# A change to a kernel

A Trainium2 kernel in raw Bass for eight cores. Each change is traced through the code before it is run; then its result is given, and at the end why.

## The inputs

From the reference program:

~~~python
D_MODEL = 1024
BATCH = 1
SEQ = 512
DEPTH = 1
DEC_BATCH = 8
DEC_SEQ = 1
PAST_LEN = 512
PAGE_SIZE = 128
HEAD_DIM = 64
HEADS_PER_GROUP = 4
DIL_GROUPS = ((128, 1), (512, 4), (2048, 16))
N_ATT_GROUPS = len(DIL_GROUPS)
ATT_WIDTH = N_ATT_GROUPS * HEADS_PER_GROUP * HEAD_DIM
ATT_OUT = HEADS_PER_GROUP * HEAD_DIM
QBLOCK = 128
POOL_WINDOWS = (2, 4, 8, 16)
N_POOL_GROUPS = len(POOL_WINDOWS)
POOL_WIDTH = D_MODEL // 2
POOL_GROUP = POOL_WIDTH // N_POOL_GROUPS
POOL_BUF = max(POOL_WINDOWS) - 1
SSM_WIDTH = D_MODEL // 2
SSM_GROUP_CH = 16
SSM_GROUPS = SSM_WIDTH // SSM_GROUP_CH
SSM_STATE = 64
N_BRANCH = 3
IN_COLS = 3 * ATT_WIDTH + POOL_WIDTH + SSM_WIDTH + N_BRANCH * D_MODEL
SPLIT_POINTS = (ATT_WIDTH, 2 * ATT_WIDTH, 3 * ATT_WIDTH,
                3 * ATT_WIDTH + POOL_WIDTH, 3 * ATT_WIDTH + POOL_WIDTH + SSM_WIDTH)
D_FF = ((8 * D_MODEL + 3 * 256 - 1) // (3 * 256)) * 256
ALPHA = (2 * DEPTH) ** 0.25
BETA = (8 * DEPTH) ** -0.25
LN_EPS = 1e-5
~~~

The reference program's inputs, by name, type and shape, before any split over the cores:

~~~text
x_prompt: float32 [1, 512, 1024]
x_sample: float32 [8, 1, 1024]
cache_k_w128: float32 [1, 8, 128, 4, 64]
cache_v_w128: float32 [1, 8, 128, 4, 64]
cache_k_w512: float32 [1, 8, 512, 4, 64]
cache_v_w512: float32 [1, 8, 512, 4, 64]
cache_k_w2048: float32 [1, 8, 512, 4, 64]
cache_v_w2048: float32 [1, 8, 512, 4, 64]
state_pool: float32 [1, 8, 15, 512]
state_ssm_re: float32 [1, 8, 32, 64]
state_ssm_im: float32 [1, 8, 32, 64]
w_in: float32 [1, 1024, 6400]
pool_w: float32 [1, 4, 128, 128]
pool_scale: float32 [1, 512]
ssm_lambda_re: float32 [1, 32, 64]
ssm_lambda_im: float32 [1, 32, 64]
ssm_b_re: float32 [1, 32, 64, 16]
ssm_b_im: float32 [1, 32, 64, 16]
ssm_c_re: float32 [1, 32, 16, 64]
ssm_c_im: float32 [1, 32, 16, 64]
ssm_d: float32 [1, 512]
ssm_log_step: float32 [1, 32]
ssm_w_glu: float32 [1, 512, 512]
w_br_att: float32 [1, 256, 1024]
w_br_pool: float32 [1, 512, 1024]
w_br_ssm: float32 [1, 512, 1024]
w_out: float32 [1, 1024, 1024]
ln1_g: float32 [1, 1024]
ln1_b: float32 [1, 1024]
ffn_w_gate: float32 [1, 1024, 2816]
ffn_w_up: float32 [1, 1024, 2816]
ffn_w_down: float32 [1, 2816, 1024]
ln2_g: float32 [1, 1024]
ln2_b: float32 [1, 1024]
~~~

## The kernel

This version passes the check below. Parts that the changes do not touch are left out, as marked.

~~~python
import math
from contextlib import ExitStack
import numpy as np
import concourse.bass as bass
from concourse import mybir
F32 = mybir.dt.float32
I32 = mybir.dt.int32
ALU = mybir.AluOpType
ACT = mybir.ActivationFunctionType
AX = mybir.AxisListType
P = 128
CORES = 8
D = 1024
SEQ, DEC = 512, 8
KD = D // P
FF = 2816
KF = FF // P
N_GROUPS, HEADS, E = 3, 4, 64
# ... lines 19 to 22 left out
PBUF = 15
MIX = 512
ATT = N_GROUPS * HEADS * E
COL_K, COL_V, COL_POOL, COL_SSM, COL_GATE = ATT, 2 * ATT, 3 * ATT, 3 * ATT + MIX, 3 * ATT + 2 * MIX
CH = 8
OWN = SEQ // CH
T = OWN + 1
# ... lines 30 to 35 left out
BIG = 1e30
ROUND = 1.5 * 2.0 ** 23
SLOPE = [[2.0 ** (-8.0 * (HEADS * g + h + 1) / 12) for h in range(HEADS)] for g in range(N_GROUPS)]
KEYS = SEQ + 2 * OWN + OWN
HALF_COLS, QUART = D // 2, D // 4
WIDE = HALF_COLS + QUART
PAIRS = 16
DKEYS = (P, P, PAST // DILATION[2])
DK = sum(DKEYS)
DCOLS = DK + N_GROUPS
TILES = 4
QUAD = P // TILES
# ... lines 48 to 50 left out
def group_table():
    win = "w_in"
    out = [(f"U{c}", KD, [(win, COL_SSM + P * c)]) for c in range(4)]
    wide = {f"{n}0{h}": [(win, c + P * h)] for n, c in (("K", COL_K), ("V", COL_V)) for h in range(2)}
    out += [("K00", KD, wide["K00"]),
            ("Q", KD, [(win, P * n) for n in range(6)]),
            ("K01", KD, wide["K01"]),
            ("K1", KD, [(win, COL_K + 256 + P * h) for h in range(2)]),
# ... lines 59 to 66 stand in the diff
        out += [(name, k, [(w, P * o) for o in range(4 if name == "GLU" else 8)])]
# ... lines 68 to 76 left out
for _name, _, _ in GROUPS:
    FIRST[_name] = sum(BLOCKS_OF[n] for n in FIRST)
N_BLOCKS = sum(BLOCKS_OF.values())
CHUNK = 16
N_CHUNKS = N_BLOCKS // CHUNK
assert N_BLOCKS % CHUNK == 0
# ... lines 83 to 91 stand in the diff
TAKEN_CHUNK, LAST_TAKEN = {}, {}
_whole = _halves = 0
for _name, _k, _panels in GROUPS:
    if _name in ROWS:
        assert FIRST[_name] % CHUNK == 0 and BLOCKS_OF[_name] % CHUNK == 0
        for _c in range(FIRST[_name] // CHUNK, (FIRST[_name] + BLOCKS_OF[_name]) // CHUNK):
# ... lines 98 to 106 stand in the diff
            for _b in range(_k):
                PANEL_OF_CHUNK[(FIRST[_name] + _j * _k + _b) // CHUNK] = (_whole, _halves)
        PANELS[_name] = (0, _halves) if _name in IN_HALVES else (_whole, 0)
VEC = {}
for _name, _n in (("ln1_g", 8), ("ln1_b", 8), ("ln2_g", 8), ("ln2_b", 8), ("pool_scale", 4), ("ssm_d", 4), ("lam_re", 16),
                  ("lam_im", 16), ("log_step", 16), ("h0_re", 16), ("h0_im", 16), ("rfix", 8)):
    _at = sum(s.stop - s.start for s in VEC.values())
    VEC[_name] = slice(_at, _at + _n)
# ... lines 115 to 130 stand in the diff
    starts = {first: count for first, count in AREAS.values()}
    for i in range(N_CHUNKS):
# ... lines 133 to 142 left out
def build(nc, io):
    ctx = ExitStack()
    with ctx:
        place = [((nc.sbuf_base + 31) // 32) * 32]
        def region(size):
            where = place[0]
            place[0] += (size + 31) // 32 * 32
            return where
        def at(name, shape, dt=F32, offset=None):
            where = region(4 * int(np.prod(shape[1:]))) if offset is None else offset
            return nc.alloc_sbuf_tensor_at(name, shape, dt, offset=where)
# ... lines 154 to 156 left out
            def at(self, name, shape, dt=F32):
                t = at(name, shape, dt, self.start + self.next)
                self.next += (4 * int(np.prod(shape[1:])) + 31) // 32 * 32
                assert self.next <= self.end, (name, self.next)
                return t
# ... lines 162 to 164 left out
            def at(self, name, shape):
                t = at(name, shape, F32, self.next)
                self.next += (4 * int(np.prod(shape[1:])) + 31) // 32 * 32
                assert self.next <= self.end, (name, self.next)
                return t
        ring_slots = [at(f"ring{n}", [P, CHUNK * P]) for n in range(RING0)]
        vec = at("vec", [P, N_VEC])
        ones = at("ones", [P, P])
        small = at("small", [P, 32])
        tg_place = region(4 * 3 * WIDE)
        tg = at("tg", [P, 3, WIDE], F32, tg_place)
        stat = at("stat", [P, 2, 6])
# ... lines 177 to 185 left out
        yp = at("yp", [P, 4, T])
# ... lines 187 to 196 left out
        dbias = at("dbias", [HEADS, DCOLS])
# ... lines 198 to 201 left out
        u_ssm = at("u_ssm", [P, 4, CH, T], F32, ring_area("u", region(4 * 4 * CH * T)))
# ... lines 203 to 206 left out
        early = Area(49312)
        ring_area("early", early.start)
        tail = Over(early.start + 4 * CHUNK * P * AREAS["early"][1], early.start + early.end)
        acc = tail.at("acc", [P, 2, 2 * HALF_COLS])
# ... lines 211 to 220 left out
        ust = [early.at(f"ust{n}", [P, 8, T]) for n in range(4)]
        vsb = early.at("vsb", [P, 4, 2 * T])
        wrot = early.at("wrot", [P, 2, 4, OWN])
        grot = early.at("grot", [P, 2, 4, OWN])
# ... lines 225 to 231 stand in the diff
        ident = at("ident", [P, P])
        q_t = at("q_t", [P, 6, T])
        att = Area(40608)
        k0, v0 = att.at("k0", [P, 2, COLS]), att.at("v0", [P, 2, COLS])
# ... lines 236 to 247 stand in the diff
        vd = att.at("vd", [P, 2, N_GROUPS])
        ptd = att.at("ptd", [P, 3, HEADS])
        late = Over(att.start, att.start + att.end)
        z, wide, m = (late.at(n, [P, WIDE]) for n in ("z", "wide", "m"))
        m_t = late.at("m_t", [P, KD, T])
        xh = late.at("xh", [P, WIDE])
        x1_t = late.at("x1_t", [P, KD, T])
        f_t = late.at("f_t", [P, KF, T])
# ... lines 256 to 259 left out
        ps = ctx.enter_context(nc.psum_tensor("ps", [P, 8, 512], F32))
        sems = {}
        def sem(name):
            if name not in sems:
                sems[name] = ctx.enter_context(nc.semaphore(name))
            return sems[name]
        panel_done, half_done = sem("panel_done"), [sem("half_done0"), sem("half_done1")]
        drained = [sem("drained0"), sem("drained1")]
        tile_done = [sem(f"tile_done{q}") for q in range(TILES)]
        def wait_tiles(engine, n):
            for q in range(TILES):
                engine.wait_ge(tile_done[q], n)
        def wait_panels(engine, count):
            whole, halves = count
            if whole:
                engine.wait_ge(panel_done, whole)
            if halves:
                for g in range(2):
                    engine.wait_ge(half_done[g], halves)
        def wait_group(engine, name):
            if name in ROWS:
# ... lines 281 to 291 stand in the diff
            engine.wait_ge(drained[slot_of(name)], INDEX[name] // 2 + 1)
        def bank(name, n=0):
            if name in PAIR:
                return ps[:, 4 + 2 * slot_of(name) + n, :]
            return ps[:, 2 * slot_of(name) + n, :]
        def narrow(name, panels, width=T, first=0):
# ... lines 298 to 304 left out
        own = x_own[:, :, 1, :]
# ... lines 306 to 312 left out
        def _(sp):
            half = CHUNK * P // 2
            def weights(i):
                turn = users[slots[i]].index(i)
                if turn:
                    before = users[slots[i]][turn - 1]
                    if before in TILED_CHUNK:
                        wait_tiles(sp, TILED_CHUNK[before])
                        if before in TAKEN_CHUNK:
                            sp.wait_ge(sem("taken_done"), TAKEN_CHUNK[before])
                    else:
                        wait_panels(sp, PANEL_OF_CHUNK[before])
                elif i == AREAS["u"][0]:
                    for ct in range(4):
                        sp.wait_ge(sem(f"stacked{ct}"), 16 * 8)
                elif i == AREAS["x"][0]:
                    wait_group(sp, "V01")
                    sp.wait_ge(sem("xbar_done"), 1)
                    sp.wait_ge(sem("own_done"), 2)
                elif i == AREAS["early"][0]:
                    sp.wait_ge(sem("h_done"), 4)
                if i == LATE_CONSTANTS:
                    for t, src in ((g2, "g2"), (b2, "b2")):
                        sp.dma_start(t[:, :], io[src]).then_inc(sem("gb_in"), 16)
                if i < N_CHUNKS - 1:
                    sp.dma_start(ring_slots[slots[i]][:, :], io["stream"][i]).then_inc(sem(f"chunk_in{slots[i]}"), 16)
# ... lines 339 to 349 stand in the diff
                    sp.dma_start(ring_slots[0][:, 0:half], io["stream"][0][:, 0:half]).then_inc(sem("first_in"), 16)
# ... lines 351 to 364 stand in the diff
            sp.wait_ge(sem("y_done"), 2)
            sp.dma_start(io["out_yd"], yout[QUAD - 1::QUAD, HALF_COLS:]).then_inc(sem("y_sent"), 16)
            sp.wait_ge(sem("y_sent"), 32)
        @block.gpsimd
        def _(pool):
            count = [0]
            tt = nc.gpsimd.tensor_tensor
            def link(ins):
                count[0] += 1
                ins.then_inc(sem("pool_seq"), 1)
                pool.wait_ge(sem("pool_seq"), count[0])
# ... lines 376 to 381 stand in the diff
            nc.gpsimd.tensor_copy(own, x[:, :, OWN0:COLS]).then_inc(sem("own_done"), 1)
            nc.gpsimd.tensor_copy(x_own[:, :, 4, :], x[:, :, OWN0:COLS]).then_inc(sem("own_done"), 1)
            pool.wait_ge(sem("ident_in"), 16)
            nc.gpsimd.tensor_scalar(eye2[:, :], ident[:, :], 2.0 * ALPHA, None, ALU.mult).then_inc(sem("eye_done"), 1)
            wait_drained(pool, "V01")
            wait_drained(pool, "KV2")
# ... lines 388 to 403 left out
        def _(pe):
            mm = nc.tensor.matmul
            def tr(out, in_):
                n = in_.partition_size()
                return nc.tensor.transpose(out, in_, ident[0:n, 0:n])
# ... lines 409 to 438 left out
            def gemm(name, blocks, panels):
                if name[0] != "U":
                    start_group(name)
                for j in range(panels):
# ... lines 443 to 458 left out
                    if name == "POOL":
                        c = T * (j % 2) + OWN
                        ins = mm(moves(name, j, 0)[0][1][:, c:c + 1], spool[:, P * j:P * j + P], sel[:, j:j + 1], start=False, stop=True,
                                 skip_group_check=True)
                    if name not in IN_HALVES:
                        ins.then_inc(panel_done, 1)
            def tiled(name):
                if name != "OUT":
                    start_group(name)
                blocks, panels = ROWS[name]
                n = P * panels
                half = n // 2
                dec = QUART
                src = {"BP": yp, "BS": ys, "BA": ya, "OUT": m_t, "DN": f_t}.get(name, x1_t if name[:2] == "FF" else own)
                seeded = name in ("OUT", "DN")
# ... lines 474 to 476 left out
                taken = TAKEN.get(name, 0)
                for i, k in enumerate(order):
                    b = FIRST[name] + i * panels
                    c = b // CHUNK
                    if b % CHUNK == 0:
# ... lines 482 to 509 stand in the diff
                            if used:
                                ins.then_inc(tile_done[q], 1)
                    for s in INSIDE.get((name, i), []):
# ... lines 513 to 523 stand in the diff
                        q = 2 * (k // 4) + g
                        mm(bank(name)[QUAD * q:QUAD * q + QUAD, P * (k % 4):P * (k % 4) + P], src[:, k, QUAD * g:QUAD * g + QUAD], eye2[:, :],
                           start=k % 4 == 0, stop=False, skip_group_check=True)
                for k in range(KD):
                    q = k // 2
# ... lines 529 to 555 stand in the diff
                    pe.wait_ge(sem("ft_done"), i - 1)
# ... lines 557 to 611 left out
                    pe.wait_ge(sem("scored"), hc)
# ... lines 613 to 629 left out
                pe.wait_ge(sem("scored"), 2)
# ... lines 631 to 720 left out
        def _(act):
            A = nc.scalar.activation
            def load(dst, src, name):
                act.dma_start(dst, src).then_inc(sem(name), 16)
# ... lines 725 to 729 left out
            load(bb[:, :, :, :], io["b"], "b_in")
# ... lines 731 to 737 stand in the diff
                    load(same[:, :, :], io["same"], "same_in")
# ... lines 739 to 750 stand in the diff
                if name[0] == "U":
# ... lines 752 to 756 left out
                    A(u_own[:, n, :], bank(name, 1)[:, OWN0 - SPLIT:COLS - SPLIT], ACT.Copy).then_inc(done, 1)
                elif name[:2] in ("K0", "V0"):
                    dst, n = {"K": k0, "V": v0}[name[0]], int(name[-1])
                    A(dst[:, n, 0:SPLIT], bank(name)[:, 0:SPLIT], ACT.Copy)
                    A(dst[:, n, SPLIT:COLS], bank(name, 1)[:, 0:COLS - SPLIT], ACT.Copy).then_inc(done, 1)
                elif name in ("K1", "V1"):
                    A((k1 if name == "K1" else v1)[:, :, :], narrow(name, 2, W1), ACT.Copy).then_inc(done, 1)
                elif name == "KV2":
                    A(k2[:, :, :], narrow(name, 2), ACT.Copy)
                    A(v2[:, :, :], narrow(name, 2, T, 2 * T), ACT.Copy).then_inc(done, 1)
                elif name == "Q":
                    A(q_t[:, :, :], narrow(name, 6), ACT.Copy).then_inc(done, 1)
                elif name == "POOL":
                    both = ps[:, 2 * slot_of(name):2 * slot_of(name) + 2, T:3 * T].rearrange("p b (g t) -> p b g t", g=2)
# ... lines 771 to 777 stand in the diff
            def bt_copy(ct):
                act.wait_ge(sem("bt_turned"), ct + 1)
                if ct:
                    for g in range(2):
                        act.wait_ge(sem(f"v_formed{g}"), ct)
                A(bt[:, :, :, :].rearrange("p n q s -> p n (q s)"), ps[:, 6:8, :], ACT.Copy).then_inc(sem("bt_copied"), 1)
            def v_copy(ct):
# ... lines 785 to 789 left out
            def vtok_copy():
# ... lines 791 to 794 left out
            def exp(hc):
# ... lines 796 to 803 left out
            def decode_exp():
# ... lines 805 to 813 left out
            def ya_copy():
                act.wait_ge(sem("pv_formed"), 2)
                act.wait_ge(sem("kv_sent"), 32)
                A(ya[:, :, :], ps[:, 4, 0:2 * T].rearrange("p (o t) -> p o t", o=2), ACT.Copy).then_inc(sem("ya_done"), 1)
            def gelu():
                act.wait_ge(sem("gel_in"), 1)
                A(gtmp[:, :, :], gtmp[:, :, :], ACT.Tanh, scale=math.sqrt(2 / math.pi)).then_inc(sem("gel_tanh"), 1)
            def std(n):
                A(small[:, 16:17], small[:, 0:1], ACT.Sqrt)
# ... lines 823 to 834 stand in the diff
                        ins = A(x1_t[:, k, 0:OWN], ps[:, c, OWN * h:OWN * h + OWN], ACT.Identity, bias=s, scale=g)
                    ins.then_inc(sem("x1_act"), 1)
            def f_tanh(i):
# ... lines 838 to 841 left out
                src = ff_part(name, 0)
                dst = ft[:, i % 2, 0:src.shape[1] * P].rearrange("p (a c) -> p a c", c=P)
                A(dst, src, ACT.Tanh, scale=0.5).then_inc(sem("f_tanh"), 1)
            def f_copy(i):
# ... lines 846 to 852 left out
                else:
                    A(f_t[:, 4 * i:4 * i + 2, 0:OWN], ps[:, c, 0:P].rearrange("p (h t) -> p h t", h=2), ACT.Copy)
                    A(f_t[:, 4 * i:4 * i + 2, OWN:T], ps[:, c, P:2 * P].rearrange("p (h r) -> p h r", h=2)[:, :, QUAD - 1:QUAD],
                      ACT.Copy).then_inc(sem("ft_done"), 1)
            def send_kv():
                for n, name in enumerate(("out_k", "out_v")):
                    act.wait_ge(sem("kv_packed"), n + 1)
                    act.dma_start(io[name], (k_out, v_out)[n][:, :, :]).then_inc(sem("kv_sent"), 16)
            def send_rest():
                wait_drained(act, "POOL")
# ... lines 863 to 871 stand in the diff
                else:
                    step[0](*step[1:])
# ... lines 874 to 886 left out
        def _(dve):
            V = nc.vector
            count = [0]
            told = {}
            def link(ins):
                count[0] += 1
                ins.then_inc(sem("dve_seq"), 1)
                dve.wait_ge(sem("dve_seq"), count[0])
            def tell(ins, name):
                told[name] = told.get(name, 0) + 1
                ins.then_inc(sem(name), 1)
                dve.wait_ge(sem(name), told[name])
# ... lines 899 to 1003 left out
            def spread():
                V.memset(e[:, 0, :, 0:1], 1.0)
                link(V.memset(e[:, 1, :, 0:1], 0.0))
                for k in range(6):
                    c = 1 << k
                    s_r, s_i = (rot[:, k, n, :].unsqueeze(1).unsqueeze(3).broadcast_to([P, 2, PAIRS, c]) for n in range(2))
                    w1, w2 = (x[:, 0:2 * PAIRS * c].rearrange("p (n q c) -> p n q c", n=2, q=PAIRS) for x in (t1, t2))
                    cmul(e[:, 0, :, c:2 * c], e[:, 1, :, c:2 * c], e[:, :, :, 0:c], s_r, s_i, False, w1, w2, lambda x, n: x[:, n])
# ... lines 1012 to 1019 stand in the diff
                link(V.memset(decay[:, :, 0:1], 0.0))
                dve.wait_ge(sem("v_copied"), ct + 1)
# ... lines 1022 to 1030 left out
                tell(ins, "v_used")
                cmul(h[:, 0, :, 0:OWN], h[:, 1, :, 0:OWN], grot[:, :, :, :], e_r, e_i, False, w1, w2, lambda x, n: x[:, n])
# ... lines 1033 to 1042 stand in the diff
                dve.wait_ge(sem("exp_done"), hc + 1)
# ... lines 1044 to 1070 left out
                V.tensor_tensor(yp[:, :, :], ps[:, 5, 0:4 * T].rearrange("p (o t) -> p o t", o=4), s, ALU.mult).then_inc(sem("yp_done"), 1)
# ... lines 1072 to 1074 left out
            def branch(name):
# ... lines 1076 to 1088 left out
                if name == "BS":
                    for i, part in enumerate(PARTS):
# ... lines 1091 to 1093 left out
                        else:
# ... lines 1095 to 1122 stand in the diff
                V.bn_aggr(mv[:, 0, :], ps[:, 5, 256:256 + 12])
                tell(V.bn_aggr(mv[:, 1, :], ps[:, 5, 288:288 + 24]), "var_done")
# ... lines 1125 to 1127 left out
            def norm_first():
# ... lines 1129 to 1152 stand in the diff
                wait_group(dve, name)
# ... lines 1154 to 1158 left out
                    dve.wait_ge(sem("f_turned"), i - 1)
# ... lines 1160 to 1170 stand in the diff
                    if b % CHUNK == 0 or i == first:
                        dve.wait_ge(sem(f"chunk_in{slots[c]}"), 16 * (users[slots[c]].index(c) + 1))
                    if name == "DN" and k % 4 == 0:
                        dve.wait_ge(sem("ft_done"), k // 4 + 1)
                    w = ring_slots[slots[c]][:, P * (b % CHUNK):P * (b % CHUNK) + n]
                    out, token = acc[:, side, 0:n], src[:, k, T - 1:T]
                    if i == 0:
                        older = list(TAKEN).index(name) - 2
                        if older >= 0:
                            wait_group(dve, list(TAKEN)[older])
                        ins = V.tensor_scalar(out, w, token, None, ALU.mult)
                    else:
                        ins = V.scalar_tensor_tensor(out, w, token, out, ALU.mult, ALU.add)
                    if (b + panels) % CHUNK == 0 or i == TAKEN[name] - 1:
                        tell(ins, "taken_done")
                    else:
                        link(ins)
# ... lines 1188 to 1192 left out
                    V.scalar_tensor_tensor(yout[:, part], both_banks("DN")[:, part], mv[:, kind, 0:1], g2[:, part], ALU.subtract, ALU.mult
                                           ).then_inc(sem("y_scaled"), 1)
# ... lines 1195 to 1230 left out
                    ins = V.scalar_tensor_tensor(diff[:, g, :], bank("POOL", g // 2)[:, c:c + T], 1.0 / POOL_W[g], upool[:, g, :],
                                                 ALU.mult, ALU.subtract)
# ... lines 1233 to 1242 left out
            scan(1)
# ... lines 1244 to 1264 stand in the diff
            branch("BS")
# ... lines 1266 to 1279 left out
def core_constants(core):
# ... lines 1281 to 1284 left out
        key_j[c:c + OWN], key_s[c:c + OWN] = j, s
# ... lines 1286 to 1300 stand in the diff
    dbias = np.stack([-np.array([SLOPE[g][h] for g in group]) * dist * E ** 0.5 for h in range(HEADS)]).astype(np.float32)
    rfix = np.empty((P, 4, 2), np.float32)
    sel = np.zeros((PBUF, 4), np.float32)
# ... lines 1304 to 1308 left out
    mask = np.stack([r[:, None] // n == np.arange(TILES)[None, :] for n in (P // 2, QUAD)], axis=1)
# ... lines 1310 to 1317 stand in the diff
    io = {n: nc.dram_tensor(n, s, F32, kind="ExternalInput").ap() for n, s in shapes.items()}
    io.update({n: nc.dram_tensor(n, s, F32, kind="ExternalOutput").ap() for n, s in outs.items()})
# ... lines 1320 to 1325 left out
def core_inputs(core, a):
# ... lines 1327 to 1336 left out
    cols["h0_re"], cols["h0_im"] = pairs(a["state_ssm_re"][0, core]), pairs(a["state_ssm_im"][0, core])
# ... lines 1338 to 1349 stand in the diff
    for g in range(N_GROUPS):
# ... lines 1351 to 1359 left out
def weight_stream(a):
    blocks = []
    for name, k, panels in GROUPS:
# ... lines 1363 to 1380 left out
        return np.stack([r.results[c][name] for c in range(CORES)])
# ... lines 1382 to 1401 left out
~~~

## The check

Each version is built for the chip and then run in the instruction-level simulator with its race detector on. The run must end, and the outputs must be finite and agree with the reference within bounds. A version can fail by a data race, a semaphore race, a deadlock, NaN or inf, wrong values, a read of memory that it has not written, or a refusal by the build. The simulator fills memory that was never written with NaN and refuses most reads of bytes that still belong to an earlier tile.

## Change 1, to the kernel above

~~~diff
--- before.py
+++ after.py
@@ -59,8 +59,8 @@
             ("V1", KD, [(win, COL_V + 256 + P * h) for h in range(2)]),
             ("V00", KD, wide["V00"]),
             ("KV2", KD, [(win, c + 512 + P * h) for c in (COL_K, COL_V) for h in range(2)]),
-            ("V01", KD, wide["V01"]),
-            ("POOL", KD, [(win, COL_POOL + P * g) for g in range(4)])]
+            ("POOL", KD, [(win, COL_POOL + P * g) for g in range(4)]),
+            ("V01", KD, wide["V01"])]
     for b, name in ((0, "GA"), (1, "GP"), (2, "GS")):
         out += [(name, KD, [(win, COL_GATE + D * b + P * o) for o in range(8)])]
     for name, w, k in (("BP", "w_br_pool", 4), ("GLU", "ssm_w_glu", 4), ("BA", "w_br_att", 2), ("BS", "w_br_ssm", 4), ("OUT", "w_out", KD)):
@@ -83,9 +83,10 @@
 IN_HALVES = ("Q", "KV2", "GLU")
 ROWS = {name: (k, len(panels)) for name, k, panels in GROUPS
         if name in ("GA", "GP", "GS", "BP", "BS", "BA", "OUT", "DN") or name[:2] == "FF"}
-TAKEN = {"GA": 6, "GP": 6, "GS": 6, "OUT": 6}
+TAKEN = {"GA": 7, "GP": 6, "GS": 8, "BP": 4, "OUT": 5}
 TAKEN.update({f"FF{i}": 6 for i in range(N_FF)})
-TAKEN["DN"] = 18
+TAKEN["FF0"] = 5
+TAKEN["DN"] = 16
 def k_order(name):
     return KORDER if name == "OUT" or name[:2] == "FF" else tuple(range(ROWS[name][0]))
 PANELS, PANEL_OF_CHUNK, TILED_CHUNK, LAST_TILED = {}, {}, {}, {}
@@ -98,9 +99,9 @@
             TILED_CHUNK[_c] = 1 + max([0, *TILED_CHUNK.values(), *LAST_TILED.values()])
             if _c < (FIRST[_name] + TAKEN.get(_name, 0) * len(_panels)) / CHUNK:
                 LAST_TAKEN[_name] = TAKEN_CHUNK[_c] = len(TAKEN_CHUNK) + 1
-        if _name == "DN":
+        if _name in ("OUT", "DN"):
             TILED_CHUNK[_c] += 2
-        LAST_TILED[_name] = TILED_CHUNK[_c] + (_name in TAKEN and _name != "DN")
+        LAST_TILED[_name] = TILED_CHUNK[_c] + (_name in TAKEN and _name not in ("OUT", "DN"))
     else:
         for _j in range(len(_panels)):
             _whole, _halves = _whole + (_name not in IN_HALVES), _halves + (_name in IN_HALVES)
@@ -115,16 +116,15 @@
 N_VEC = sum(s.stop - s.start for s in VEC.values())
 X_PIECES = ((0, 2), (2, 4), (4, 6), (6, 8))
 PAIR = ("U0", "U1")
-IDLE = {"start": 20, "x1": 4}
+IDLE = {"start": 20, "x1": 2}
 AFTER = {"K00": [("bt", 0)], "Q": [("v", 0), ("bt", 1)], "K01": [("v", 1)], "K1": [("bt", 2)], "V1": [("v", 2)], "V00": [("bt", 3)],
-         "KV2": [("v", 3)], "V01": [("vtok",)], "POOL": [("scores", 0)]}
+         "KV2": [("v", 3)], "V01": [("vtok",), ("scores", 0)]}
 INSIDE = {("GA", 3): [("scores", 1)], ("GA", 7): [("turn", 0)], ("GP", 3): [("turn", 1), ("dscores",)], ("GP", 7): [("y",)],
           ("GS", 1): [("dturn",)], ("GS", 2): [("pm",)], ("GS", 4): [("pv",)]}
 TAKEN_SIDE = {name: n % 2 for n, name in enumerate(TAKEN)}
 RING0 = 7
-BRIEF = {"tg": 7, "sc": 8}
-FREE0 = RING0 + len(BRIEF)
-AREAS = {"u": (10, 1), "x": (19, 2), "early": (21, 4)}
+BRIEF = {"sc": 11, "tg": 12}
+AREAS = {"u": (9, 1), "early": (21, 4), "x": (26, 2)}
 LATE_CONSTANTS = 45
 def chunk_slots():
     free, slots, n = list(range(RING0)), [], RING0
@@ -225,7 +225,9 @@
         decay = early.at("decay", [P, 4, OWN])
         hd = early.at("hd", [P, 2, PAIRS])
         cw = at("cw", [P, 2, PAIRS, 32])
-        hst = at("hst", [P, 4, 2, 4, T])
+        hst_place = region(4 * 4 * 2 * 4 * T)
+        hst = at("hst", [P, 4, 2, 4, T], F32, hst_place)
+        c_raw = at("c_raw", [P, 2, PAIRS, 16], F32, hst_place)
         poolw = at("poolw", [P, 4, P])
         spool = at("spool", [PBUF, MIX])
         sel = at("sel", [PBUF, 4])
@@ -236,12 +238,12 @@
         k1, v1 = att.at("k1", [P, 2, W1]), att.at("v1", [P, 2, W1])
         k2, v2 = att.at("k2", [P, 2, T]), att.at("v2", [P, 2, T])
         v_tok = att.at("v_tok", [P, 6, 2 * P])
-        bias = att.at("bias", [P, 2, KEYS])
+        bias = att.at("bias", [P, KEYS])
         sc_place = att.start + att.next
         sc = att.at("sc", [P, 2, KEYS])
         pt = att.at("pt", [P, 2, 6 * P])
         ring_slots += [nc.alloc_sbuf_tensor_at(f"brief_{name}", [P, CHUNK * P], F32, offset=where)
-                       for name, where in (("tg", tg_place), ("sc", sc_place))]
+                       for name, where in (("sc", sc_place), ("tg", tg_place))]
         kc = att.at("kc", [P, 2, DCOLS])
         cv = att.at("cv", [P, 3, 2 * P])
         qbd = att.at("qbd", [P, N_GROUPS, 2, HEADS])
@@ -281,11 +283,6 @@
                 wait_tiles(engine, LAST_TILED[name])
             else:
                 wait_panels(engine, PANELS[name])
-        def wait_chunk(engine, i):
-            if i in TILED_CHUNK:
-                wait_tiles(engine, TILED_CHUNK[i])
-            else:
-                wait_panels(engine, PANEL_OF_CHUNK[i])
         def slot_of(name):
             return INDEX[name] % 2
         def wait_drained(engine, name):
@@ -339,11 +336,6 @@
                 else:
                     sp.dma_start(ring_slots[slots[i]][:, 0:half], io["stream"][i][:, 0:half]).then_inc(sem(f"chunk_in{slots[i]}"), 16)
                     sp.dma_start(ring_slots[slots[i]][:, half:], io["stream"][i][:, half:]).then_inc(sem("last_in"), 16)
-            def stack(ct):
-                wait_drained(sp, f"U{ct}")
-                sp.wait_ge(sem("stack_zeros"), 1)
-                for g in range(8):
-                    sp.dma_start(ust[ct][:, g, :], u_ssm[16 * g:16 * g + 16, ct, :, :]).then_inc(sem(f"stacked{ct}"), 16)
             sp.dma_start(vec[:, :], io["vec"]).then_inc(sem("vec_in"), 16)
             for n, (k, end) in enumerate(X_PIECES):
                 if n == 0:
@@ -351,14 +343,7 @@
                 if n == 2:
                     sp.dma_start(ring_slots[0][:, half:], io["stream"][0][:, half:]).then_inc(sem("chunk_in0"), 16)
                 sp.dma_start(x[:, k:end, :], io["x"][:, k:end, :]).then_inc(sem(f"x_in{n}"), 16)
-            for i in range(1, FREE0):
-                weights(i)
-            stack(0)
-            stack(1)
-            weights(FREE0)
-            stack(2)
-            stack(3)
-            for i in range(FREE0 + 1, N_CHUNKS):
+            for i in range(1, N_CHUNKS):
                 weights(i)
             sp.wait_ge(sem("y_done"), 1)
             sp.dma_start(io["out_y"], yout[:, 0:HALF_COLS]).then_inc(sem("y_sent"), 16)
@@ -376,6 +361,7 @@
             nc.gpsimd.memset(ones[:, :], 1.0)
             nc.gpsimd.memset(small[:, 0:1], EPS)
             nc.gpsimd.memset(qbd[:, :, :, :], 0.0).then_inc(sem("ones_set"), 1)
+            nc.gpsimd.memset(cw[:, :, :, :], 0.0)
             nc.gpsimd.memset(u_ssm[:, :, 0:CH - 1, OWN:], 0.0).then_inc(sem("stack_zeros"), 1)
             for n in range(len(X_PIECES)):
                 pool.wait_ge(sem(f"x_in{n}"), 16)
@@ -482,28 +468,35 @@
                         pe.wait_ge(sem(f"chunk_in{slots[c]}"), 16 * (users[slots[c]].index(c) + 1))
                     if name == "OUT" and i % 4 == 0:
                         pe.wait_ge(sem("mt_act"), 1)
-                        pe.wait_ge(sem("mt_dve"), i // 4 + 1)
+                        if i:
+                            pe.wait_ge(sem("mt_dve"), 2)
                     if name == "FF0" and i % 2 == 0:
-                        pe.wait_ge(sem("x1_dve"), 1)
-                        pe.wait_ge(sem(("x1_act", "x1_dve")[i // 2 % 2]), (1, 2, 2, 3)[i // 2])
+                        pe.wait_ge(sem(("x1_act", "x1_dve")[i // 2 % 2]), (1, 1, 2, 3)[i // 2])
+                        if i == 4:
+                            pe.wait_ge(sem("x1_dve"), 2)
                     if name == "DN" and k % 4 == 0:
                         pe.wait_ge(sem("ft_done"), k // 4 + 1)
                     w = ring_slots[slots[c]][:, P * (b % CHUNK):P * (b % CHUNK) + n]
                     first, last = i == 0 and not seeded, i == blocks - 1
                     used = (b + panels) % CHUNK == 0
                     at_ = [half * (q // 2) if name == f"FF{N_FF - 1}" else dec * q for q in range(TILES)]
-                    if name == "DN" and last:
-                        pe.wait_ge(sem("last_in"), 16)
+                    if seeded and last:
+                        if name == "DN":
+                            pe.wait_ge(sem("last_in"), 16)
                         for q in range(TILES):
-                            mm(bank(name, 1)[QUAD * q:QUAD * q + QUAD, 0:dec], src[:, k, T - QUAD:T], w[:, at_[q]:at_[q] + dec],
-                               start=False, stop=True, skip_group_check=True).then_inc(tile_done[q], 1)
+                            ins = mm(bank(name, 1)[QUAD * q:QUAD * q + QUAD, 0:dec], src[:, k, T - QUAD:T], w[:, at_[q]:at_[q] + dec],
+                                     start=False, stop=name == "DN", skip_group_check=True)
+                            if name == "DN":
+                                ins.then_inc(tile_done[q], 1)
+                        if name == "OUT":
+                            closing(name, at_, True)
                     for q in range(TILES):
                         h, g = q // 2, q % 2
                         ins = mm(bank(name)[QUAD * q:QUAD * q + QUAD, 0:half], src[:, k, QUAD * g:QUAD * g + QUAD],
                                  w[:, half * h:half * h + half], start=first, stop=last, skip_group_check=seeded)
-                        if used and (i < taken or name == "DN" and last):
+                        if used and (i < taken or seeded and last):
                             ins.then_inc(tile_done[q], 1)
-                    if i >= taken and not (name == "DN" and last):
+                    if i >= taken and not (seeded and last):
                         for q in range(TILES):
                             ins = mm(bank(name, 1)[QUAD * q:QUAD * q + QUAD, 0:dec], src[:, k, T - QUAD:T], w[:, at_[q]:at_[q] + dec],
                                      start=i == taken and not seeded, stop=last and (name == "DN" or not taken), skip_group_check=seeded or taken > 0)
@@ -513,11 +506,13 @@
                         todo[s[0]](*s[1:])
                     if name == "DN" and i == 8:
                         turn_f(N_FF - 1)
-                    if taken and i == (blocks - 3 if name == "DN" else blocks - 1):
-                        pe.wait_ge(sem("taken_done"), LAST_TAKEN[name])
-                        for q in range(TILES):
-                            mm(bank(name, 1)[QUAD * q:QUAD * q + QUAD, 0:dec], ones[:, 0:QUAD], acc[:, TAKEN_SIDE[name], at_[q]:at_[q] + dec],
-                               start=False, stop=last, skip_group_check=True).then_inc(tile_done[q], 1)
+                    if taken and name != "OUT" and i == (blocks - 3 if name == "DN" else blocks - 1):
+                        closing(name, at_, last)
+            def closing(name, at_, last):
+                pe.wait_ge(sem("taken_done"), LAST_TAKEN[name])
+                for q in range(TILES):
+                    mm(bank(name, 1)[QUAD * q:QUAD * q + QUAD, 0:QUART], ones[:, 0:QUAD], acc[:, TAKEN_SIDE[name], at_[q]:at_[q] + QUART],
+                       start=name not in ("OUT", "DN") and TAKEN[name] == ROWS[name][0], stop=last, skip_group_check=True).then_inc(tile_done[q], 1)
             def residual(name, src):
                 for k in range(KD):
                     for g in range(2):
@@ -529,27 +524,22 @@
                     mm(bank(name, 1)[QUAD * q:QUAD * q + QUAD, P * (k % 2):P * (k % 2) + P], src[:, k, T - QUAD:T], eye2[:, :],
                        start=k % 2 == 0, stop=False, skip_group_check=True)
             def turn_m():
-                pe.wait_ge(sem("m_done"), 1)
-                for b in range(2):
-                    ins = tr(ps[:, 5, P * b:P * b + P], m[:, HALF_COLS + P * b:HALF_COLS + P * b + P])
-                ins.then_inc(sem("m_turned"), 1)
-                for n, c in enumerate((4, 6)):
-                    pe.wait_ge(sem("m_done"), n + 2)
+                for n, c in enumerate((4, 6, 5)):
+                    pe.wait_ge(sem("m_done"), n + 1)
                     for b in range(2):
                         ins = tr(ps[:, c, P * b:P * b + P], m[:, 2 * P * n + P * b:2 * P * n + P * b + P])
                     ins.then_inc(sem("m_turned"), 1)
             def turn_x():
                 pe.wait_ge(sem("xh_done"), 1)
-                for b in range(2):
-                    ins = tr(ps[:, 5, P * b:P * b + P], xh[:, HALF_COLS + P * b:HALF_COLS + P * b + P])
-                ins.then_inc(sem("x_turned"), 1)
-                pe.wait_ge(sem("xh_done"), 2)
                 for b, c in ((0, 4), (1, 6)):
                     tr(ps[:, c, 0:P], xh[:, P * b:P * b + P]).then_inc(sem("x_turned"), 1)
+                pe.wait_ge(sem("xh_done"), 2)
+                for b, c in ((2, 7), (3, 5)):
+                    tr(ps[:, c, 0:P], xh[:, P * b:P * b + P]).then_inc(sem("x_turned"), 1)
                 wait_drained(pe, "OUT")
-                tr(ps[:, 7, 0:P], xh[:, 2 * P:3 * P]).then_inc(sem("x_turned"), 1)
-                pe.wait_ge(sem("x1_dve"), 1)
-                tr(ps[:, 5, 0:P], xh[:, 3 * P:4 * P]).then_inc(sem("x_turned"), 1)
+                for b in range(2):
+                    ins = tr(ps[:, 5, P + P * b:2 * P + P * b], xh[:, HALF_COLS + P * b:HALF_COLS + P * b + P])
+                ins.then_inc(sem("x_turned"), 1)
             def turn_f(i):
                 wait_drained(pe, f"FF{i}")
                 if i >= 2:
@@ -731,7 +721,7 @@
             load(ident[:, :], io["ident"], "ident_in")
             def loads(n):
                 if n == 0:
-                    load(cw[:, :, :, :], io["c"], "c_in")
+                    load(c_raw[:, :, :, :], io["c"], "c_in")
                     load(spool[:, :], io["spool"], "const_in")
                     load(sel[:, :], io["sel"], "const_in")
                 elif n == 1:
@@ -739,12 +729,25 @@
                     load(mask[:, :, :], io["mask"], "same_in")
                     load(poolw[:, :, :], io["poolw"], "poolw_in")
                 elif n == 2:
-                    load(bias[:, :, :], io["bias"], "bias_in")
+                    load(bias[:, :], io["bias"], "bias_in")
                     load(dbias[:, :], io["dbias"], "bias_in")
                 else:
                     load(kc[:, :, 0:DK], io["kc"], "kc_in")
                     load(cv[:, 0:2, :], io["cv"][:, 0:2, :], "cv_in")
                     load(cv[0:DKEYS[2], 2, :], io["cv"][0:DKEYS[2], 2, :], "cv_in")
+            def spread_c():
+                act.wait_ge(sem("c_in"), 16)
+                act.wait_ge(sem("stack_zeros"), 1)
+                for n, sign in enumerate((1.0, -1.0)):
+                    for g in range(2):
+                        r = slice(E * g, E * g + E)
+                        ins = A(cw[r, n, :, 16 * g:16 * g + 16], c_raw[r, n, :, :], ACT.Copy, scale=sign)
+                ins.then_inc(sem("c_spread"), 1)
+            def stack(ct):
+                wait_drained(act, f"U{ct}")
+                act.wait_ge(sem("stack_zeros"), 1)
+                for g in range(8):
+                    act.dma_start(ust[ct][:, g, :], u_ssm[16 * g:16 * g + 16, ct, :, :]).then_inc(sem(f"stacked{ct}"), 16)
             def drain(name):
                 wait_group(act, name)
                 done = drained[slot_of(name)]
@@ -771,7 +774,7 @@
                     A(upool[:, :, :].rearrange("p (b g) t -> p b g t", g=2), both, ACT.Copy).then_inc(sem("upool_done"), 1)
                 elif name[0] == "G" and name != "GLU":
                     if name == "GA":
-                        wait_chunk(act, BRIEF["tg"])
+                        wait_panels(act, PANEL_OF_CHUNK[BRIEF["tg"]])
                     A(tg[:, "APS".index(name[1]), :], both_banks(name), ACT.Tanh, scale=0.5).then_inc(done, 1)
                 elif name == "GLU":
                     A(gtmp[:, :, :], narrow(name, 4), ACT.Tanh, scale=0.25).then_inc(done, 1)
@@ -823,12 +826,12 @@
                 act.wait_ge(sem("var_done"), n + 1)
                 A(std_t[:, :], mv[:, :, 1], ACT.Sqrt, bias=small[:, 0:1]).then_inc(sem("std_done"), 1)
             def m_copy():
-                act.wait_ge(sem("m_turned"), 2)
+                act.wait_ge(sem("m_turned"), 1)
                 A(m_t[:, :, 0:OWN].rearrange("p (h b) t -> p b h t", h=2)[:, 0:2],
                   ps[:, 4, 0:2 * P].rearrange("p (b h t) -> p b h t", b=2, h=2), ACT.Copy).then_inc(sem("mt_act"), 1)
             def x1_copy():
                 for b, c in ((0, 4), (2, 7)):
-                    act.wait_ge(sem("x_turned"), b + 2)
+                    act.wait_ge(sem("x_turned"), b + 1)
                     for h in range(2):
                         k = 4 * h + b
                         g, s = (vec[:, VEC[f"ln1_{v}"]][:, k:k + 1] for v in "gb")
@@ -863,9 +866,10 @@
                 act.dma_start(io["out_pool"], upool[:, :, :]).then_inc(sem("pool_sent"), 16)
                 act.wait_ge(sem("h_done"), 4)
                 act.dma_start(io["out_h"], hfin[:, :, :, :]).then_inc(sem("h_sent"), 16)
-            for step in ("U0", (loads, 0), "U1", (loads, 1), "U2", (loads, 2), "U3", (loads, 3), "K00", (bt_copy, 0), "Q", (v_copy, 0),
+            for step in ("U0", (stack, 0), "U1", (stack, 1), (loads, 0), (loads, 1), "U2", (stack, 2), (loads, 2), "U3", (stack, 3), (loads, 3), (spread_c,),
+                         "K00", (bt_copy, 0), "Q", (v_copy, 0),
                          (bt_copy, 1), "K01", (v_copy, 1), "K1", (bt_copy, 2), "V1", (v_copy, 2), "V00", (bt_copy, 3), "KV2", (v_copy, 3),
-                         "V01", (vtok_copy,), "POOL", (exp, 0), (exp, 1), "GA", (send_kv,), (turned, 0), (turned, 1), (decode_exp,),
+                         "POOL", "V01", (vtok_copy,), (exp, 0), (exp, 1), "GA", (send_kv,), (turned, 0), (turned, 1), (decode_exp,),
                          "GP", (gelu,), (send_rest,), (decode_turned,), (ya_copy,), "GS", "GLU"):
                 if isinstance(step, str):
                     drain(step)
@@ -1012,8 +1016,7 @@
                 h0 = vec[:, VEC["h0_re"].start:VEC["h0_im"].stop].rearrange("p (n a) -> p n a", n=2)
                 s_r, s_i = (v(n).unsqueeze(1).broadcast_to([P, 2, PAIRS]) for n in (LBR, LBI))
                 cmul(hd[:, 0], hd[:, 1], h0, s_r, s_i, False, par[:, W1_:W1_ + 2, :], par[:, W3_:W3_ + 2, :], lambda x, n: x[:, n, :])
-                dve.wait_ge(sem("c_in"), 16)
-                link(V.tensor_scalar(cw[:, 1], cw[:, 1], -1.0, None, ALU.mult))
+                dve.wait_ge(sem("c_spread"), 1)
             def scan(ct):
                 aq = slice(4 * ct, 4 * ct + 4)
                 link(V.tensor_copy(decay[:, :, :], par[:, A8, aq].unsqueeze(2).broadcast_to([P, 4, OWN])))
@@ -1033,10 +1036,11 @@
                 tell(V.tensor_copy(hfin[:, :, aq, :], h[:, :, :, OWN - 1:T]), "h_done")
             def scores(hc):
                 if hc == 0:
-                    wait_chunk(dve, BRIEF["sc"])
+                    wait_panels(dve, PANEL_OF_CHUNK[BRIEF["sc"]])
                 dve.wait_ge(sem("s_formed"), hc + 1)
-                V.tensor_tensor(sc[:, hc, 0:SEQ], ps[:, 7, :], bias[:, hc, 0:SEQ], ALU.add)
-                tell(V.tensor_tensor(sc[:, hc, SEQ:KEYS], ps[:, 6, 0:KEYS - SEQ], bias[:, hc, SEQ:KEYS], ALU.add), "scored")
+                ratio = SLOPE[0][2 * hc] / SLOPE[0][0]
+                V.scalar_tensor_tensor(sc[:, hc, 0:SEQ], bias[:, 0:SEQ], ratio, ps[:, 7, :], ALU.mult, ALU.add)
+                tell(V.scalar_tensor_tensor(sc[:, hc, SEQ:KEYS], bias[:, SEQ:KEYS], ratio, ps[:, 6, 0:KEYS - SEQ], ALU.mult, ALU.add), "scored")
                 link(V.reduce_max(small[:, 2 + hc:3 + hc], sc[:, hc, :], AX.X))
                 tell(V.tensor_scalar(small[:, 4 + hc:5 + hc], small[:, 2 + hc:3 + hc], -E ** -0.5, None, ALU.mult), "max_done")
             def normalise(hc):
@@ -1095,28 +1099,23 @@
                             ins.then_inc(done, 1)
                             wait_drained(dve, name)
                         tell(V.scalar_tensor_tensor(m[:, part], wide[:, part], 0.25, z[:, part], ALU.mult, ALU.add), "m_done")
-            PARTS = (slice(HALF_COLS, WIDE), slice(0, QUART), slice(QUART, HALF_COLS))
-            def decode_column(ready, src, dst):
-                dve.wait_ge(sem(ready), 1)
+            PARTS = (slice(0, QUART), slice(QUART, HALF_COLS), slice(HALF_COLS, WIDE))
+            def decode_column(ready, count, src, dst):
+                dve.wait_ge(sem(ready), count)
                 view = src.rearrange("p (b q r) -> p q b r", b=2, q=TILES)[:, :, :, QUAD - 1]
                 return view, dst[:, :, T - 1].rearrange("p (q b) -> p q b", q=TILES)
             def m_copy():
-                view, dst = decode_column("m_turned", ps[:, 5, 0:2 * P], m_t)
-                V.tensor_copy(dst, view).then_inc(sem("mt_dve"), 1)
-                dve.wait_ge(sem("m_turned"), 3)
+                dve.wait_ge(sem("m_turned"), 2)
                 V.tensor_copy(m_t[:, :, 0:OWN].rearrange("p (h b) t -> p b h t", h=2)[:, 2:4],
                               ps[:, 6, 0:2 * P].rearrange("p (b h t) -> p b h t", b=2, h=2)).then_inc(sem("mt_dve"), 1)
+                view, dst = decode_column("m_turned", 3, ps[:, 5, 0:2 * P], m_t)
+                V.tensor_copy(dst, view).then_inc(sem("mt_dve"), 1)
             def moments(n, name):
                 dve.wait_ge(sem("same_in"), 32)
-                if name == "DN":
-                    wait_tiles(dve, LAST_TILED[name] - 1)
-                    V.bn_stats(stat[:, 1, :], bank(name, 1)[:, 0:QUART])
-                    wait_group(dve, name)
-                    link(V.bn_stats(stat[:, 0, :], bank(name)[:, 0:HALF_COLS]))
-                else:
-                    wait_group(dve, name)
-                    V.bn_stats(stat[:, 0, :], bank(name)[:, 0:HALF_COLS])
-                    link(V.bn_stats(stat[:, 1, :], bank(name, 1)[:, 0:QUART]))
+                wait_tiles(dve, LAST_TILED[name] - 1)
+                V.bn_stats(stat[:, 1, :], bank(name, 1)[:, 0:QUART])
+                wait_group(dve, name)
+                link(V.bn_stats(stat[:, 0, :], bank(name)[:, 0:HALF_COLS]))
                 tell(V.tensor_tensor(rstat[:, :, :, :], stat[:, :, :].unsqueeze(2).broadcast_to([P, 2, TILES, 6]),
                                      mask[:, :, :].unsqueeze(3).broadcast_to([P, 2, TILES, 6]), ALU.mult), "stat_done")
                 dve.wait_ge(sem("stat_spread"), n + 1)
@@ -1129,24 +1128,26 @@
                 moments(0, "OUT")
                 inverse(0)
                 for i, part in enumerate(PARTS):
-                    kind = 1 if i == 0 else 0
+                    kind = i // 2
                     ins = V.tensor_scalar(xh[:, part], both_banks("OUT")[:, part], mv[:, kind, 0:1], rstd[:, kind:kind + 1],
                                           ALU.subtract, ALU.mult)
                     if i < 2:
                         ins.then_inc(sem("xh_done"), 1)
                     else:
                         ins.then_inc(drained[slot_of("OUT")], 1)
-                view, dst = decode_column("x_turned", ps[:, 5, 0:2 * P], x1_t)
-                g, b = (vec[:, VEC[f"ln1_{c}"]].rearrange("p (q b) -> p q b", q=TILES) for c in "gb")
-                link(V.tensor_tensor(dst, view, g, ALU.mult))
-                tell(V.tensor_tensor(dst, dst, b, ALU.add), "x1_dve")
-                for b, c in ((1, 6), (3, 5)):
-                    dve.wait_ge(sem("x_turned"), b + 2)
+                def main(b, c):
+                    dve.wait_ge(sem("x_turned"), b + 1)
                     for h in range(2):
                         k = 4 * h + b
                         g, s = (vec[:, VEC[f"ln1_{v}"]][:, k:k + 1] for v in "gb")
                         ins = V.tensor_scalar(x1_t[:, k, 0:OWN], ps[:, c, OWN * h:OWN * h + OWN], g, s, ALU.mult, ALU.add)
                     ins.then_inc(sem("x1_dve"), 1)
+                main(1, 6)
+                view, dst = decode_column("x_turned", 5, ps[:, 5, P:3 * P], x1_t)
+                g, b = (vec[:, VEC[f"ln1_{c}"]].rearrange("p (q b) -> p q b", q=TILES) for c in "gb")
+                link(V.tensor_tensor(dst, view, g, ALU.mult))
+                V.tensor_tensor(dst, dst, b, ALU.add).then_inc(sem("x1_dve"), 1)
+                main(3, 5)
             def swiglu(i):
                 name = f"FF{i}"
                 dve.wait_ge(sem("f_tanh"), i + 1)
@@ -1160,11 +1161,15 @@
                 V.tensor_tensor(o_, s_, up, ALU.mult).then_inc(drained[slot_of(name)], 1)
             def take(name, first, last):
                 blocks, panels = ROWS[name]
-                n, side, src = P * panels, TAKEN_SIDE[name], {"D": f_t, "F": x1_t, "G": own, "O": m_t}[name[0]]
+                n, side, src = P * panels, TAKEN_SIDE[name], {"D": f_t, "F": x1_t, "G": own, "O": m_t, "B": yp}[name[0]]
                 if name == "GA":
                     dve.wait_ge(sem("own_done"), 1)
                 if name == "OUT":
-                    dve.wait_ge(sem("mt_dve"), 1)
+                    dve.wait_ge(sem("mt_dve"), 2)
+                if name == "FF0":
+                    dve.wait_ge(sem("x1_dve"), 2)
+                if name == "BP":
+                    dve.wait_ge(sem("yp_done"), 1)
                 for i, k in list(enumerate(k_order(name)))[first:last]:
                     b = FIRST[name] + i * panels
                     c = b // CHUNK
@@ -1244,21 +1249,24 @@
             averages()
             scan(2)
             scan(3)
+            take("GA", 0, 5)
             pool_diff()
             dve.wait_ge(sem("bias_in"), 32)
             scores(0)
-            take("GA", 0, 3)
+            take("GA", 5, 6)
             scores(1)
             normalise(0)
-            take("GA", 3, 6)
+            take("GA", 6, 7)
             normalise(1)
             take("GP", 0, 4)
             decode()
             take("GP", 4, 6)
             take("GS", 0, 1)
             gelu()
-            take("GS", 1, 6)
+            take("GS", 1, 5)
             pool_scale()
+            take("GS", 5, 8)
+            take("BP", 0, 4)
             branch("BP")
             glu()
             branch("BA")
@@ -1286,15 +1294,15 @@
     q = CH * j + CH - 1
     cols = np.arange(PARTNER0, SEQ)
     keys = [np.arange(SEQ), cols, np.arange(OWN0, SEQ)]
-    bias = np.empty((P, 2, KEYS), np.float32)
-    for h in range(HEADS):
+    bias = np.empty((P, KEYS), np.float32)
+    for h in range(2):
         at = 0
         for g in range(N_GROUPS):
             p = CH * key_j[keys[g]] + key_s[keys[g]]
             dist = q[:, None] - p[None, :]
             seen = (dist >= 0) & (dist <= WINDOWS[g]) & (dist % DILATION[g] == 0) & (p + core - (CH - 1) >= 0)[None, :]
             r = slice(64 * (h % 2), 64 * (h % 2) + 64)
-            bias[r, h // 2, at:at + len(p)] = np.where(seen, -SLOPE[g][h] * dist * E ** 0.5, -BIG)
+            bias[r, at:at + len(p)] = np.where(seen, -SLOPE[g][h] * dist * E ** 0.5, -BIG)
             at += len(p)
     dist = np.concatenate([np.arange(n, 0, -1) * d for n, d in zip(DKEYS, DILATION)] + [np.zeros(N_GROUPS)])
     group = np.concatenate([np.repeat(np.arange(N_GROUPS), DKEYS), np.arange(N_GROUPS)])
@@ -1310,8 +1318,8 @@
     return {"bias": bias, "dbias": dbias, "rfix": rfix.reshape(P, 8), "sel": sel, "ident": np.eye(P, dtype=np.float32), "same": same, "mask": mask}
 def build_program(nc):
     shapes = {"stream": [N_CHUNKS, P, CHUNK * P], "x": [P, KD, COLS], "vec": [P, N_VEC], "b": [P, 2, PAIRS, 16],
-              "c": [P, 2, PAIRS, 32], "ident": [P, P], "spool": [PBUF, MIX], "sel": [PBUF, 4],
-              "poolw": [P, 4, P], "bias": [P, 2, KEYS], "dbias": [HEADS, DCOLS], "kc": [P, 2, DK], "cv": [P, 3, 2 * P],
+              "c": [P, 2, PAIRS, 16], "ident": [P, P], "spool": [PBUF, MIX], "sel": [PBUF, 4],
+              "poolw": [P, 4, P], "bias": [P, KEYS], "dbias": [HEADS, DCOLS], "kc": [P, 2, DK], "cv": [P, 3, 2 * P],
               "same": [P, 2, P], "mask": [P, 2, TILES], "g2": [P, WIDE], "b2": [P, WIDE]}
     outs = {"out_k": [P, 6, T], "out_v": [P, 6, T], "out_pool": [P, 4, T], "out_h": [P, 2, PAIRS, 2], "out_y": [P, HALF_COLS],
             "out_yd": [TILES, QUART]}
@@ -1338,12 +1346,12 @@
     const = core_constants(core)
     cols["rfix"] = const.pop("rfix")
     out["vec"] = np.concatenate([cols[n] for n in VEC], axis=1)
-    b, c = np.zeros((2, E, 2, PAIRS, 16), np.float32), np.zeros((2, E, 2, PAIRS, 2, 16), np.float32)
+    b, c = np.zeros((2, E, 2, PAIRS, 16), np.float32), np.zeros((2, E, 2, PAIRS, 16), np.float32)
     for n, (bn, cn) in enumerate((("ssm_b_re", "ssm_c_re"), ("ssm_b_im", "ssm_c_im"))):
         for g in range(2):
             b[g, :, n, :, :] = a[bn][0].reshape(PAIRS, 2, E, 16)[:, g].transpose(1, 0, 2)
-            c[g, :, n, :, g, :] = a[cn][0].reshape(PAIRS, 2, 16, E)[:, g].transpose(2, 0, 1)
-    out["b"], out["c"] = b.reshape(P, 2, PAIRS, 16), c.reshape(P, 2, PAIRS, 32)
+            c[g, :, n, :, :] = a[cn][0].reshape(PAIRS, 2, 16, E)[:, g].transpose(2, 0, 1)
+    out["b"], out["c"] = b.reshape(P, 2, PAIRS, 16), c.reshape(P, 2, PAIRS, 16)
     out["spool"] = a["state_pool"][0, core]
     out["poolw"] = a["pool_w"][0].transpose(1, 0, 2)
     keys, values = [], np.zeros((P, 3, 2 * P), np.float32)
~~~

### Trace

1. Hunks in order.
- Groups: POOL moves ahead of V01.
- `TAKEN`: GA 7, GP 6, GS 8, BP 4, OUT 5, FF0 5, DN 16.
- `TILED_CHUNK[_c] += 2` and the `LAST_TILED` exception now cover OUT as well as DN.
- IDLE, AFTER, BRIEF, AREAS: sc takes chunk 11, tg chunk 12; area u from 9, early 21, x 26.
- `c_raw` is laid over `hst`; `bias` shrinks to [P, KEYS]; `wait_chunk` goes.
- `stack` moves from SP to ACT; the SP loop becomes 1..N_CHUNKS; Pool zeroes `cw`.
- `tiled`: new waits on `mt_dve` and `x1_*`; OUT closes inside its last trip; `closing` is split out.
- `turn_m`, `turn_x`, `m_copy`, `x1_copy`, `PARTS`, `decode_column`, `norm_first` put the decode part last.
- `moments` uses the two-stage `tile_done` wait for both names.
- `scores` scales `bias` by a ratio; `take` gains BP; the DVE order and the host arrays follow.

2. Group layout. Blocks: U 32, K00 40, Q 88, K01 96, K1 112, V1 128, V00 136, KV2 168, POOL 200, V01 208. 208 / 16 = 13, so GA starts on a chunk boundary and the assert holds. Chunks 11 (blocks 176–191) and 12 (192–207) both lie in untiled groups, so `PANEL_OF_CHUNK[BRIEF["sc"]]` and `PANEL_OF_CHUNK[BRIEF["tg"]]` exist as keys.

3. Is the TAKEN bookkeeping consistent for the groups before OUT? GA has 8 trips of 8 panels, two trips per chunk. Main matmuls increment `tile_done` at i=1, 3, 5 (i < 7); i=7 is not below 7, so the decode matmul increments there; `closing` adds one: 5. The tables give four chunks plus 1 = 5. GP, with 6, is the same. GS with 8: i=1, 3, 5, 7 by main, closing one more: 5. BP has 4 trips, two chunks, `TAKEN` 4: i=1, 3, then closing: 3, against 2 + 1. GS and BP never issue a decode matmul, and `start=name not in ("OUT", "DN") and TAKEN[name] == ROWS[name][0]` makes closing the group's start. BA and BS are not in TAKEN: one decode increment per chunk. The base count entering OUT therefore agrees between code and tables; call it B.

4. OUT, tables. Four chunks: `TILED_CHUNK[_c] = 1 + max(...)` yields B+1, B+2, B+3, B+4. After the loop, `if _name in ("OUT", "DN"): TILED_CHUNK[_c] += 2` makes the last B+6. `LAST_TILED[_name] = TILED_CHUNK[_c] + (... not in ("OUT", "DN"))` adds 0. So `LAST_TILED["OUT"]` = B+6.

5. OUT, increments per quadrant q, with taken = 5 and blocks = 8.
- i=0: not used. i=1: used, i < 5, main: B+1.
- i=2: none. i=3: main: B+2.
- i=4: not used. i=5: used; `i < taken` is false and it is not last, so main gives nothing; the branch `i >= taken and not (seeded and last)` reaches `if used: ins.then_inc(tile_done[q], 1)`: B+3.
- i=6: decode issued, not used.
- i=7: the decode matmul increments only under `if name == "DN":`, so nothing. `closing(name, at_, True)` increments once: B+4. Main, `used and (... seeded and last)`: B+5. The late decode branch is skipped, and the final closing is barred by `name != "OUT"`.
The total is B+5, one less than the table.

6. Does the same formula hold for DN, so that the reading of it is right? DN has 22 trips, 11 chunks. Nine chunks through i=17: with taken 16, i=1..15 by main and i=17 by decode give 9. i=19: decode 10, then closing 11 (blocks - 3 = 19). i=21: decode 12 (the DN branch), main 13. Table: 11 + 2 = 13. The `+= 2` counts closing and the last decode increment. OUT has only closing as an extra, so its table is one too high.

7. Could another increment make up the missing one? `residual` writes OUT's banks with no `then_inc`; both of its loops are printed. FF0 is the next tiled group, but its first trip waits `x1_act` ≥ 1. ACT raises that in `x1_copy` after `x_turned` ≥ 1; PE raises `x_turned` after `xh_done` ≥ 1; DVE raises `xh_done` in `norm_first` after `moments(0, "OUT")`. Lines 409–438 are left out and cannot be checked; no printed line there increments `tile_done`.

8. The wait. `wait_tiles(dve, LAST_TILED[name] - 1)` asks B+5, which is met after i=7's main matmuls. `wait_group(dve, name)` then asks B+6 on each `tile_done[q]`. DVE stops there, `xh_done` never rises, PE stops in `turn_x`, and ACT waits on DVE's statistics. The cycle is closed on every schedule.

9. `turn_x` banks. x_turned counts bank 4, 6, 7, 5, then bank 5 columns 128–383. DVE reads bank 6 at count 2, and touches bank 5 only after count 5; ACT reads banks 4 and 7 at counts 1 and 3. PE's writes to bank 5 end before DVE reads it. The Trainium skill's PSUM page makes it an error for two engines to access the same bank and quadrant at once; here the `x_turned` counts keep each reader behind PE's writes.

10. `m_t` for OUT. The decode token columns are used only from i=5, after `mt_dve` ≥ 2 at i=4; `take` waits for 2 as well. DVE's first `mt_dve` is the bank-6 copy, its second the decode column, so count 2 covers both.

11. `cw` and `hst`. Pool's memset of `cw` precedes the memset that raises `stack_zeros`; ACT waits it and `c_in`, then writes the diagonal blocks with signs +1 and -1, where DVE earlier negated the second half. DVE waits `c_spread`, before its scans. Does a left-out line write `hst` earlier? The printed lines do not show one.

12. `scores`. SLOPE[g][h+2]/SLOPE[g][h] is 2^(-8·2/12) for every g and h, equal to `ratio` at hc=1; masked entries stay near -4e29. One PSUM input and one SBUF input are legal for VectorE by that same PSUM page. The host fills `bias` rows for h = 0 and 1, both partition halves.

13. Weighing. The remaining places hold on the printed lines. The count for OUT does not: B+5 is produced and B+6 is awaited, with every later producer behind that wait. No earlier failure was found, so the forecast is that the run stops, with DVE waiting in `moments(0, "OUT")`.

Verdict before the run: it deadlocks (chance of passing: 4 in 100).

### Result

The version deadlocked.

~~~text
DeadlockException: Deadlock detected!
simulate(): machine quiescent with 38 timeline(s) still parked — deadlock:
  core 0 I-1529: parked on SemWait { wait: SyncWait { sync_type: semaphore, id: 184, ant_name: Some("stat_done"), wait_mode: sem_ge_imm, wait_value: Some(1), wait_reg: None }, receive_overhead_ns: 29 }
  core 0 I-2241: parked on SemWait { wait: SyncWait { sync_type: semaphore, id: 208, ant_name: Some("var_done"), wait_mode: sem_ge_imm, wait_value: Some(1), wait_reg: None }, receive_overhead_ns: 8 }
[cut]
~~~

## Trying a fix

Steps 4 to 8 of the trace found it. PE waits on `stat_done` and ACT on `var_done`, both for 1, behind DVE in `moments(0, "OUT")`. `TILED_CHUNK[_c] += 2` overcounts OUT by one; only DN's last decode matmul increments. The table must add one for OUT.

~~~diff
--- before.py
+++ after.py
@@ -101,5 +101,5 @@
                 LAST_TAKEN[_name] = TAKEN_CHUNK[_c] = len(TAKEN_CHUNK) + 1
         if _name in ("OUT", "DN"):
-            TILED_CHUNK[_c] += 2
+            TILED_CHUNK[_c] += 1 + (_name == "DN")
         LAST_TILED[_name] = TILED_CHUNK[_c] + (_name in TAKEN and _name not in ("OUT", "DN"))
     else:
~~~

OUT now ends at B+5. `moments` waits for B+4, which `closing` raises after the last decode matmul, before it reads bank 1, and for B+5 before it reads bank 0. FF0 and later groups start from B+5, matching PE, and DN keeps its two extras. The risk is in what never ran: the reordered `turn_x`, the x1 copies and left-out `take` calls. The printed waits there agree, so a pass is likely. Chance of passing: 84 in 100.

The patched version passed the check.

The pass confirms OUT's total of B+5, and that nothing the deadlock hid fails the check; the patched version was not run on a chip. The patch cures the fault and gives up no overlap and no part of the change. That PE is what waits on `stat_done` was a guess at a left-out line: no printed PE line names it. The part of the message shown does not name DVE's own wait on `tile_done` either; that wait follows from the count and from the pass after the table alone was changed. No other place to mend shows, and no run tested the other hunks alone.

## Why change 1 failed

The rule, from the code, is that a wait can ask only for increments that are not themselves behind it. Before the change `+= 2` served DN alone. OUT had four chunk increments, the last by its decode matmul at i=7, and one from `closing`'s forerunner; the table matched them with four chunks and the one that `LAST_TILED` added. A chip would hang too; not run.

The trace in hindsight. The forecast was right. Steps 4 and 5 decided it, and step 6 tested the reading of the table on DN; the patched version changes only OUT's extra.

Step 8 is false in "PE stops in `turn_x`": `moments` needs `stat_spread` before any `xh_done`, so PE likely stops at a left-out wait for `stat_done`, earlier than `turn_x`. Its "ACT waits on DVE's statistics" fits `var_done`.

Step 7 could not check lines 409–438 for a stray `tile_done` increment; the deadlock, and the pass after a change of the table alone, settle that. Step 11's doubt about early writes to `hst` also rested on left-out lines; the patched version's pass closes it for the check.

To carry over. When a change moves, adds or drops an increment of a group, or edits the table of its counts, recount by hand the increments of each trip against the table that its waiters read, and do so for every group that newly joins a special case written for another.
